# A change to a kernel

A Trainium2 kernel in Tile. Each change is traced through the code before it is run; then its result is given, and at the end why.

## The reference

~~~python
import jax, jax.numpy as jnp
from jax import lax
import numpy as np
D_MODEL = 2048
BATCH = 1
SEQ = 256
DEPTH = 2
N_MEM = 256
NUM_MIXERS = 2
N_A = (DEPTH + 1) // 2
N_B = DEPTH // 2
MIX_WIDTH = (3 * D_MODEL) // 4
XA_HEADS = 4
XA_WIDTH = D_MODEL - MIX_WIDTH
XA_DIM = XA_WIDTH // XA_HEADS
HGRN_HEAD_DIM = 128
HGRN_HEADS = MIX_WIDTH // HGRN_HEAD_DIM
GLA_HEADS = 4
GLA_KEY_WIDTH = MIX_WIDTH // 2
GLA_DK = GLA_KEY_WIDTH // GLA_HEADS
GLA_DV = MIX_WIDTH // GLA_HEADS
GLA_GATE_RANK = 16
GLA_GATE_NORMALIZER = 16.0
CHUNK = 64
D_FF = ((8 * D_MODEL // 3 + 255) // 256) * 256
EPS = 1e-6
HGRN_IN = 4 * MIX_WIDTH + XA_WIDTH
GLA_IN = 2 * GLA_KEY_WIDTH + 2 * MIX_WIDTH + GLA_GATE_RANK + XA_WIDTH
kernel_name = "hgrn2_gla_interleaved_memxattn_trunk"
def _rmsnorm(x, gain):
    xf = x.astype(jnp.float32)
    y = xf * lax.rsqrt(jnp.mean(xf * xf, axis=-1, keepdims=True) + EPS)
    return (y * gain.astype(jnp.float32)).astype(x.dtype)
def _split_heads(t, n_heads):
    return t.reshape(t.shape[:-1] + (n_heads, t.shape[-1] // n_heads))
def _chunk_gated_linear_attention(q, k, v, log_a):
    b, t, h, dk = q.shape
    dv = v.shape[-1]
    n = t // CHUNK
    def to_chunks(u):
        return u.reshape(b, n, CHUNK, h, u.shape[-1]).transpose(1, 0, 3, 2, 4)
    mask = jnp.tril(jnp.ones((CHUNK, CHUNK), dtype=bool))
    def step(state, inp):
        qc, kc, vc, gc = inp
        cum = jnp.cumsum(gc, axis=2)
        inter = jnp.einsum('bhtd,bhde->bhte', qc * jnp.exp(cum), state)
        diff = cum[:, :, :, None, :] - cum[:, :, None, :, :]
        decay = jnp.exp(jnp.where(mask[:, :, None], diff, -jnp.inf))
        scores = jnp.einsum('bhtd,bhsd,bhtsd->bhts', qc, kc, decay)
        intra = jnp.einsum('bhts,bhse->bhte', scores, vc)
        last = cum[:, :, -1, :]
        new_state = jnp.exp(last)[..., None] * state + jnp.einsum(
            'bhsd,bhse->bhde', kc * jnp.exp(last[:, :, None, :] - cum), vc)
        return new_state, inter + intra
    s0 = jnp.zeros((b, h, dk, dv), jnp.float32)
    _, out = lax.scan(step, s0, (to_chunks(q), to_chunks(k), to_chunks(v), to_chunks(log_a)))
    return out.transpose(1, 0, 3, 2, 4).reshape(b, t, h, dv)
def _gated_head_norm(o, gain, gate_raw, n_heads):
    of = o * lax.rsqrt(jnp.mean(o * o, axis=-1, keepdims=True) + EPS) * gain.astype(jnp.float32)
    gate = jax.nn.silu(_split_heads(gate_raw.astype(jnp.float32), n_heads))
    y = of * gate
    return y.reshape(y.shape[:2] + (n_heads * y.shape[-1],))
def _hgrn2_mixer(hn, w_in, lb, onorm):
    f32 = jnp.float32
    proj = hn @ w_in
    q, f, i, g, xq = jnp.split(proj, [MIX_WIDTH, 2 * MIX_WIDTH, 3 * MIX_WIDTH, 4 * MIX_WIDTH], axis=-1)
    f = lb + (1.0 - lb) * jax.nn.sigmoid(f.astype(f32))
    log_f = jnp.log(f)
    k = 1.0 - f
    q = jax.nn.silu(q.astype(f32))
    o = _chunk_gated_linear_attention(
        _split_heads(q, HGRN_HEADS), _split_heads(k, HGRN_HEADS),
        _split_heads(i.astype(f32), HGRN_HEADS), _split_heads(log_f, HGRN_HEADS))
    y = _gated_head_norm(o, onorm, g, HGRN_HEADS)
    return y.astype(hn.dtype), xq
def _gla_mixer(hn, w_in, w_gk, b_gk, onorm):
    f32 = jnp.float32
    proj = hn @ w_in
    kw, w, r = GLA_KEY_WIDTH, MIX_WIDTH, GLA_GATE_RANK
    q, k, v, g, gk_low, xq = jnp.split(
        proj, [kw, 2 * kw, 2 * kw + w, 2 * kw + 2 * w, 2 * kw + 2 * w + r], axis=-1)
    log_a = jax.nn.log_sigmoid((gk_low @ w_gk + b_gk).astype(f32)) / GLA_GATE_NORMALIZER
    q = q.astype(f32) * (GLA_DK ** -0.5)
    o = _chunk_gated_linear_attention(
        _split_heads(q, GLA_HEADS), _split_heads(k.astype(f32), GLA_HEADS),
        _split_heads(v.astype(f32), GLA_HEADS), _split_heads(log_a, GLA_HEADS))
    y = _gated_head_norm(o, onorm, g, GLA_HEADS)
    return y.astype(hn.dtype), xq
def _memory_attention(xq, mem_n, w_kv):
    f32 = jnp.float32
    k, v = jnp.split(mem_n @ w_kv, 2, axis=-1)
    q = _split_heads(xq, XA_HEADS).astype(f32)
    k = _split_heads(k, XA_HEADS).astype(f32)
    v = _split_heads(v, XA_HEADS).astype(f32)
    s = jnp.einsum('bthd,bmhd->bhtm', q, k) * (XA_DIM ** -0.5)
    p = jax.nn.softmax(s, axis=-1)
    o = jnp.einsum('bhtm,bmhd->bthd', p, v)
    return o.reshape(o.shape[:2] + (XA_WIDTH,)).astype(xq.dtype)
def setup_inputs(seed: int = 0) -> dict:
    key = jax.random.key(seed)
    ks = jax.random.split(key, 20)
    f32 = jnp.float32
    def nrm(k, shape, scale):
        return jax.random.normal(k, shape, f32) * scale
    def gain(k, shape):
        return 1.0 + 0.02 * jax.random.normal(k, shape, f32)
    return {
        "x": jax.random.normal(ks[0], (BATCH, SEQ, D_MODEL), f32),
        "mem": jax.random.normal(ks[1], (BATCH, N_MEM, D_MODEL), f32),
        "norm_mix": gain(ks[2], (DEPTH, D_MODEL)),
        "norm_ffn": gain(ks[3], (DEPTH, D_MODEL)),
        "norm_mem": gain(ks[4], (D_MODEL,)),
        "norm_final": gain(ks[5], (D_MODEL,)),
        "hgrn_w_in": nrm(ks[6], (N_A, D_MODEL, HGRN_IN), D_MODEL ** -0.5),
        "hgrn_lb_logits": nrm(ks[7], (N_A, MIX_WIDTH), 0.5),
        "hgrn_onorm": gain(ks[8], (N_A, HGRN_HEAD_DIM)),
        "gla_w_in": nrm(ks[9], (N_B, D_MODEL, GLA_IN), D_MODEL ** -0.5),
        "gla_w_gk": nrm(ks[10], (N_B, GLA_GATE_RANK, GLA_KEY_WIDTH), GLA_GATE_RANK ** -0.5),
        "gla_b_gk": nrm(ks[11], (N_B, GLA_KEY_WIDTH), 0.01),
        "gla_onorm": gain(ks[12], (N_B, GLA_DV)),
        "w_mem_kv": nrm(ks[13], (DEPTH, D_MODEL, 2 * XA_WIDTH), D_MODEL ** -0.5),
        "w_out": nrm(ks[14], (DEPTH, D_MODEL, D_MODEL), D_MODEL ** -0.5),
        "w_gate_up": nrm(ks[15], (DEPTH, D_MODEL, 2 * D_FF), D_MODEL ** -0.5),
        "w_down": nrm(ks[16], (DEPTH, D_FF, D_MODEL), D_FF ** -0.5),
    }
def reference(x, mem, norm_mix, norm_ffn, norm_mem, norm_final,
              hgrn_w_in, hgrn_lb_logits, hgrn_onorm,
              gla_w_in, gla_w_gk, gla_b_gk, gla_onorm,
              w_mem_kv, w_out, w_gate_up, w_down):
    mem_n = _rmsnorm(mem, norm_mem)
    cs = jnp.cumsum(jax.nn.softmax(hgrn_lb_logits.astype(jnp.float32), axis=0), axis=0)
    lbs = cs - cs[0:1]
    h = x
    for layer in range(DEPTH):
        hn = _rmsnorm(h, norm_mix[layer])
        j = layer // NUM_MIXERS
        if layer % NUM_MIXERS == 0:
            y, xq = _hgrn2_mixer(hn, hgrn_w_in[j], lbs[j], hgrn_onorm[j])
        else:
            y, xq = _gla_mixer(hn, gla_w_in[j], gla_w_gk[j], gla_b_gk[j], gla_onorm[j])
        xa = _memory_attention(xq, mem_n, w_mem_kv[layer])
        h = h + jnp.concatenate([y, xa], axis=-1) @ w_out[layer]
        hn = _rmsnorm(h, norm_ffn[layer])
        gate, up = jnp.split(hn @ w_gate_up[layer], 2, axis=-1)
        h = h + (jax.nn.silu(gate) * up) @ w_down[layer]
    return _rmsnorm(h, norm_final)
_drawn_inputs = setup_inputs
def setup_inputs(seed=0):
    import zlib
    import numpy as np
    out = dict(_drawn_inputs(seed))
    spreads = {}
    factors = {'norm_ffn': 2.727,
     'norm_mem': 8.0,
     'norm_final': 7.528,
     'hgrn_onorm': 4.132,
     'gla_b_gk': 25.355,
     'gla_onorm': 40.937}
    for name, (base, spread) in spreads.items():
        noise = np.random.default_rng([zlib.crc32(name.encode()), seed]).standard_normal(out[name].shape)
        drawn = base * np.exp(spread * noise) if base else spread * noise
        out[name] = __import__('jax').numpy.asarray(drawn.astype(out[name].dtype))
    for name, factor in factors.items():
        out[name] = (out[name] * factor).astype(out[name].dtype)
    return out
~~~

## The kernel

This version passes the check below. Parts that the changes do not touch are left out, as marked.

~~~python
from contextlib import ExitStack
import numpy as np
import concourse.bass as bass
import concourse.tile as tile
from concourse import mybir
from concourse._compat import with_exitstack
F32 = mybir.dt.float32
F32R = mybir.dt.float32r
BF16 = mybir.dt.bfloat16
U8 = mybir.dt.uint8
AF = mybir.ActivationFunctionType
ALU = mybir.AluOpType
AX = mybir.AxisListType
P = 128
T = 256
NT = T // P
D = 2048
KT = D // P
NQ = KT // 4
MIX = 1536
XA = 512
XH = 4
DFF = 5632
GR = 16
DK = 192
DV = 384
EPS = 1e-6
LEVELS = (1, 2, 4, 8, 16, 32, 64)
@with_exitstack
def trunk_kernel(ctx: ExitStack, tc: tile.TileContext, x, mem, norm_mix, norm_ffn, norm_mem,
                 norm_final, hgrn_w_in, hgrn_lb_logits, hgrn_onorm, gla_w_in, gla_w_gk,
                 gla_b_gk, gla_onorm, w_mem_kv, w_out, w_gate_up, w_down, c_ident, c_mask, out):
    nc = tc.nc
    const = ctx.enter_context(tc.tile_pool(name="const", bufs=1))
    wts = ctx.enter_context(tc.tile_pool(name="wts", bufs=1))
    away = ctx.enter_context(tc.tile_pool(name="away", bufs=1, space=bass.MemoryType.DRAM))
    opp = ctx.enter_context(tc.tile_pool(name="opp", bufs=8))
    work = ctx.enter_context(tc.tile_pool(name="work", bufs=1))
    small = ctx.enter_context(tc.tile_pool(name="small", bufs=4))
    psum = ctx.enter_context(tc.tile_pool(name="psum", bufs=8, space=bass.MemoryType.PSUM))
    def bank(name):
        return psum.tile([P, 512], F32, tag="bank", name=name)
    mm_ps = aux_ps = bank
    ident = const.tile([P, P], F32, name="ident")
    nc.scalar.dma_start(out=ident, in_=c_ident)
    mem_v = mem[0].rearrange("(t p) d -> p t d", p=P)
# ... lines 47 to 55 stand in the diff
    prow = work.tile([P, P], F32, tag="scx", name="prow")
    nc.gpsimd.memset(prow, 0.0)
    h = const.tile([P, NT, D], F32, name="h")
    mask = const.tile([P, len(LEVELS) + 1, 64], U8, name="mask")
    mhalf = const.tile([P, 32], F32, name="mhalf")
# ... lines 61 to 66 stand in the diff
    g_mix = [pv[:, 0:16], pv[:, 16:32]]
    g_ffn = [pv[:, 32:48], pv[:, 48:64]]
    g_mem = gm
    g_ho = pv[:, 76:77]
    b_gk = [pv[:, 77:81], pv[:, 81:85]]
    g_go = pv[:, 85:88]
    lbt = const.tile([P, 4, 12], F32, name="lbt")
    lb = lbt[:, 2, :]
    oml = lbt[:, 3, :]
    def load_x(i):
        x_v = x[0].rearrange("(t p) d -> p t d", p=P)
        nc.sync.dma_start(out=h[:, :, i * 512:(i + 1) * 512], in_=x_v[:, :, i * 512:(i + 1) * 512])
    def load_params():
        rows = (
            (0, norm_mix.rearrange("l (k p) -> (l k) p", p=P)),
            (32, norm_ffn.rearrange("l (k p) -> (l k) p", p=P)),
            (64, hgrn_lb_logits[0].rearrange("(k p) -> k p", p=P)),
            (76, hgrn_onorm),
            (85, gla_onorm[0].rearrange("(k p) -> k p", p=P)),
        )
        for r0, src in rows:
            nc.sync.dma_start(out=prow[r0:r0 + src.shape[0], :], in_=src)
        bgk = gla_b_gk[0].rearrange("(h c) -> h c", c=DK)
        nc.sync.dma_start(out=prow[77:81, :], in_=bgk[:, 0:P])
        nc.sync.dma_start(out=prow[81:85, 0:DK - P], in_=bgk[:, P:DK])
        maskf = work.tile([P, len(LEVELS) + 1, 64], F32, tag="Q", name="maskf")
        nc.sync.dma_start(out=maskf, in_=c_mask)
        pp = aux_ps("pp")
        nc.tensor.transpose(out=pp[:, 0:P], in_=prow, identity=ident)
        nc.vector.tensor_copy(pv, pp[:, 0:P])
        nc.gpsimd.tensor_copy(mask, maskf)
        lg = pv[:, 64:76]
        nc.vector.tensor_tensor(out=lbt[:, 0, :], in0=lg, in1=lg, op=ALU.subtract)
        nc.scalar.activation(out=lbt[:, 1, :], in_=lbt[:, 0, :], func=AF.Exp)
        nc.vector.reciprocal(out=lbt[:, 2, :], in_=lbt[:, 1, :])
        nc.vector.tensor_tensor(out=lbt[:, 1, :], in0=lbt[:, 1, :], in1=lbt[:, 2, :], op=ALU.mult)
        nc.vector.tensor_tensor(out=lb, in0=lbt[:, 1, :], in1=lbt[:, 1, :], op=ALU.subtract)
        nc.vector.tensor_scalar(out=oml, in0=lb, scalar1=-1.0, scalar2=1.0, op0=ALU.mult, op1=ALU.add)
    class Engine:
        kept = False
        def __init__(self, engine):
            self.engine = engine
            self.last = self.hold = None
        def __getattr__(self, name):
            func = getattr(self.engine, name)
            def issue(*args, **kwargs):
                ins = func(*args, **kwargs)
                if Engine.kept:
                    tc.keep_in_program_order(ins)
                elif self.hold:
                    tc.add_manual_dep(ins.ins, self.hold, mybir.DependencyInfo(
                        mybir.DependencyClass.NoSync, mybir.DependencyReason.DATA), reason="held")
                self.hold, self.last = None, ins.ins.name
                return ins
            return issue
    pe, ve, ac = Engine(nc.tensor), Engine(nc.vector), Engine(nc.scalar)
    def here():
        return [(e, e.last) for e in (ve, ac)]
    def held(behind, func, *args):
        for e, last in behind:
            e.hold = last
        return func(*args)
    waiting = []
    def due(key, work):
        waiting.append((key, len(waiting), work))
        waiting.sort(key=lambda w: w[0])
    def mark(key):
        while waiting and waiting[0][0] <= key:
            waiting.pop(0)[2]()
    def rstd(ss, n, dim, name):
        v = small.tile([P, 8], F32, tag="rv", name=f"{name}_v")
        r = small.tile([P, 8], F32, tag="rr", name=f"{name}_r")
        ve.tensor_scalar(out=v[:, 0:n], in0=ss, scalar1=1.0 / dim, scalar2=EPS, op0=ALU.mult, op1=ALU.add)
        nc.gpsimd.tensor_tensor(out=r[:, 0:n], in0=v[:, 0:n], in1=mhalf[:, 0:n], op=ALU.pow)
        return r
    def square_sum(src, acc, name):
        junk = work.tile([P, 512], BF16, tag="junk", name=f"junk_{name}")
        ac.activation(out=junk[:, 0:src.shape[1]], in_=src, func=AF.Square, accum_out=acc)
    class Quad:
# ... lines 146 to 150 left out
        def put(self, k, n, ps, gain=None):
            ho = self.h[:, k:k + n, :].rearrange("p k t -> p (k t)")
            lo = self.l[:, k:k + n, :].rearrange("p k t -> p (k t)")
            if gain is None:
                ac.activation(out=ho, in_=ps, func=AF.Copy)
                ve.tensor_tensor(out=lo, in0=ps, in1=ho.bitcast(F32), op=ALU.subtract)
            else:
                ac.activation(out=ho, in_=ps, func=AF.Copy, scale=gain)
# ... lines 159 to 178 left out
    def later(*pieces):
        pending.extend(pieces)
# ... lines 181 to 191 left out
    def new_raw():
        i = n_w[0]
        n_w[0] += 1
        return i, wts.tile([P, 4, 512], F32, tag="raw", name=f"raw{i}", bufs=3)
    def split(src, name, by=2):
# ... lines 197 to 201 left out
        for k in range(0, n, by):
            j = min(k + by, n)
            ac.copy(out=both[:, 0, k:j, 0:m], in_=src[:, k:j, :])
# ... lines 205 to 207 left out
    def weights(w, k0, nk, c0, n):
        i, raw = new_raw()
        m = 1 if i == 0 else nk
        for j in range(0, nk, m):
            nc.sync.dma_start(out=raw[:, j:j + m, 0:n],
                              in_=w[(k0 + j) * P:(k0 + j + m) * P, c0:c0 + n].rearrange("(k p) c -> p k c", p=P))
        return [p for k in range(0, nk, 2) for p in split(raw[:, k:k + 2, 0:n], f"{i}_{k}", 1 if i == 0 else 2)]
    def project(quads, order, w, c0, n, name, parts=None, prep=None, by_tile=None, onto=None, key=None):
# ... lines 216 to 218 left out
            groups = [([qi], range(NT)) for qi in range(len(order))]
        else:
            groups = [(range(len(order)), [t]) for t in range(NT)]
        got = {}
        for qis, ts in groups:
            for qi in qis:
                q = order[qi]
                if prep:
                    prep(q)
                if qi not in got:
                    got[qi] = weights(w, 4 * q, 4, c0, n)
                    if key is not None:
                        mark(key + qi)
                    if onto and qi == 0:
                        for t in range(NT):
                            ac.copy(out=ps[0][t], in_=onto(t))
                for k, (hi, lo) in enumerate(got[qi]):
                    if key is None and (k == 2 or (k == 0 and qi > 0)):
                        step()
                    first = qi == 0 and k == 0 and not onto
                    last = qi == len(order) - 1 and k == 3
                    for t in ts:
                        xh, xl = quads[q].x(k, t)
                        for i, (o, m) in enumerate(parts):
                            acc = ps[i][t][:, 0:m]
                            free = dict(skip_group_check=True) if onto else {}
                            pe.matmul(acc, xh, hi[:, o:o + m], start=first, stop=False, **free)
                            pe.matmul(acc, xh, lo[:, o:o + m], start=False, stop=False, **free)
                            pe.matmul(acc, xl, hi[:, o:o + m], start=False, stop=last, **free)
            if by_tile is not None:
                by_tile(ts[0], ps[0][ts[0]])
        return ps if len(parts) > 1 else ps[0]
    PAIRS = "SSOSSOSB"
    HOMES = (("hq", "hq"),) * 4 + (("F", "K"), ("T", "sc"), ("Q", None), ("v", "gate"))
    FACTORS = {"S": ("x10", "x00", "x01", "x11", "s", "d0", "u", "z"), "O": ("x10", "x00", "x01", "x11", "d0", "d1"),
               "B": ("x10", "x00", "x01", "x11", "s", "d0", "u", "z", "d1")}
    class Forms:
        def __init__(self, p, name):
            self.kind = PAIRS[p]
            self.names = FACTORS[self.kind]
            n = len(self.names)
            th, tl = HOMES[p]
            if tl is None:
                both = work.tile([P, 2, n, P], F32R, tag=th, name=f"{name}hl")
                self.h, self.l = both[:, 0], both[:, 1]
            else:
                pool = opp if th == "hq" else work
                self.h = pool.tile([P, n, P], F32R, tag=th, name=f"{name}h")
                self.l = pool.tile([P, n, P], F32R, tag=tl, name=f"{name}l")
            self.name = name
        def get(self, name):
            i = self.names.index(name)
            return self.h[:, i, :], self.l[:, i, :]
        def put(self, ps, gains):
            g = work.tile([P, 8, P], F32, tag="stg", name=f"{self.name}g", bufs=2)
            for k in range(2):
                ac.activation(out=g[:, 2 * k:2 * k + 2, :], in_=ps[:, 2 * k * P:(2 * k + 2) * P].rearrange(
                    "p (a t) -> p a t", t=P), func=AF.Copy, scale=gains[k])
            tt = ve.tensor_tensor
            def parts(i, j, n):
                ac.copy(out=self.h[:, i:i + n, :], in_=g[:, j:j + n, :])
                tt(out=self.l[:, i:i + n, :], in0=g[:, j:j + n, :], in1=self.h[:, i:i + n, :].bitcast(F32), op=ALU.subtract)
            if self.kind == "O":
                tt(out=g[:, 4:6, :], in0=g[:, 1:3, :], in1=g[:, 0:4:3, :], op=ALU.subtract)
                parts(0, 0, 6)
                return
            ve.scalar_tensor_tensor(out=g[:, 4, :], in0=g[:, 0, :], scalar=-1.0, in1=g[:, 3, :],
                                           op0=ALU.mult, op1=ALU.subtract)
            tt(out=g[:, 5, :], in0=g[:, 1, :], in1=g[:, 0, :], op=ALU.subtract)
            tt(out=g[:, 6, :], in0=g[:, 3, :], in1=g[:, 5, :], op=ALU.subtract)
            tt(out=g[:, 7, :], in0=g[:, 2, :], in1=g[:, 6, :], op=ALU.subtract)
            parts(0, 0, 8)
            if self.kind == "B":
                tt(out=g[:, 4, :], in0=g[:, 2, :], in1=g[:, 3, :], op=ALU.subtract)
                parts(8, 4, 1)
    TIMES = {"S": (1,) * 7, "O": (0, 2, 2, 2, 2, 0, 0), "H": (0, 2, 2, 2, 1, 0, 1)}
    def load_pair(raw, w, p, c0, c1, n):
# ... lines 296 to 301 stand in the diff
                              in_=w[2 * p * P:(2 * p + 2) * P, c:c + n].rearrange("(k p) c -> p k c", p=P))
    def seven(i, raw, between=None):
        n = raw.shape[2]
        tt = ve.tensor_tensor
        b00, = split(raw[:, 0:1, :], f"{i}a")
        b11, b10 = split(raw[:, 2:4, :], f"{i}b")
        if between:
            between()
        tt(out=raw[:, 0:2, :], in0=raw[:, 0:4:2, :], in1=raw[:, 1:2, :].broadcast_to([P, 2, n]), op=ALU.subtract)
        tt(out=raw[:, 2, :], in0=raw[:, 2, :], in1=raw[:, 0, :], op=ALU.add)
        tt(out=raw[:, 3, :], in0=raw[:, 3, :], in1=raw[:, 2, :], op=ALU.subtract)
        t5, t7 = split(raw[:, 0:2, :], f"{i}c")
        t6, t4 = split(raw[:, 2:4, :], f"{i}d")
        return {1: ("x00", b00), 2: ("x01", b10), 3: ("z", b11), 4: ("x11", t4), 5: ("s", t5), 6: ("u", t6), 7: ("d0", t7)}
    def further(g):
        tt = ve.tensor_tensor
        ve.scalar_tensor_tensor(out=g[:, 4, :], in0=g[:, 1, :], scalar=-1.0, in1=g[:, 3, :], op0=ALU.mult, op1=ALU.subtract)
        tt(out=g[:, 5, :], in0=g[:, 0, :], in1=g[:, 1, :], op=ALU.subtract)
        tt(out=g[:, 6, :], in0=g[:, 3, :], in1=g[:, 5, :], op=ALU.subtract)
        tt(out=g[:, 7, :], in0=g[:, 2, :], in1=g[:, 6, :], op=ALU.subtract)
    class Pair:
        MORE = ("s", "d0", "u", "z")
        def __init__(self, name, more):
            self.main = opp.tile([P, 2, 4, P], F32R, tag="hq", name=f"{name}x")
            self.more = opp.tile([P, 2, 4, P], F32R, tag="tq", name=f"{name}m") if more else None
            self.name = name
        def x(self, k, t):
            return self.main[:, 0, 2 * k + t, :], self.main[:, 1, 2 * k + t, :]
        def get(self, name):
            if name in self.MORE:
                i = self.MORE.index(name)
                return self.more[:, 0, i, :], self.more[:, 1, i, :]
            return self.x(int(name[2]), int(name[1]))
        def put(self, ps, gains):
            v = ps.rearrange("p (a t) -> p a t", t=P)
            if self.more is None:
                for k in range(2):
                    a = slice(2 * k, 2 * k + 2)
                    ac.activation(out=self.main[:, 0, a, :], in_=v[:, a, :], func=AF.Copy, scale=gains[k])
                    ve.scalar_tensor_tensor(out=self.main[:, 1, a, :], in0=v[:, a, :], scalar=gains[k],
                                                   in1=self.main[:, 0, a, :].bitcast(F32), op0=ALU.mult, op1=ALU.subtract)
                return
            g = work.tile([P, 8, P], F32, tag="stg", name=f"{self.name}g", bufs=2)
            for k in range(2):
                a = slice(2 * k, 2 * k + 2)
                ac.activation(out=g[:, a, :], in_=v[:, a, :], func=AF.Copy, scale=gains[k])
            further(g)
            for part, j in ((self.main, 0), (self.more, 4)):
                ac.copy(out=part[:, 0], in_=g[:, j:j + 4, :])
                ve.tensor_tensor(out=part[:, 1], in0=g[:, j:j + 4, :], in1=part[:, 0].bitcast(F32), op=ALU.subtract)
    class Pairs:
        def __init__(self, a, b):
            self.pairs = a, b
        def x(self, k, t):
            return self.pairs[k // 2].x(k % 2, t)
    class More:
        def __init__(self, quad, j, tag, name):
            self.x = lambda k, t: quad.x(2 * j + k, t)
            a = slice(2 * j, 2 * j + 2)
            g = work.tile([P, 8, P], F32, tag="stg", name=f"{name}g", bufs=2)
            ve.tensor_tensor(out=g[:, 0:4, :], in0=quad.h[:, a, :].bitcast(F32).rearrange("p k (t c) -> p (k t) c", c=P),
                             in1=quad.l[:, a, :].bitcast(F32).rearrange("p k (t c) -> p (k t) c", c=P), op=ALU.add)
            further(g)
            self.more = (opp if tag == "hq" else work).tile([P, 2, 4, P], F32R, tag=tag, name=f"{name}m")
            ac.copy(out=self.more[:, 0], in_=g[:, 4:8, :])
            ve.tensor_tensor(out=self.more[:, 1], in0=g[:, 4:8, :], in1=self.more[:, 0].bitcast(F32), op=ALU.subtract)
        def get(self, name):
            if name in Pair.MORE:
                i = Pair.MORE.index(name)
                return self.more[:, 0, i, :], self.more[:, 1, i, :]
            return self.x(int(name[2]), int(name[1]))
    class Half:
        def __init__(self, quads, p):
            self.x = lambda k, t: quads[p // 2].x(p % 2 * 2 + k, t)
    def project_two(pairs, plan, w, c0, c1, n, name, give, view=lambda ps: ps, onto=None, prep=None, behind=None,
                    base=0):
        ps, out = {}, []
        if any(c.isdigit() for c in plan):
            order, plan = [base + int(c) for c in plan[::2]], plan[1::2]
        else:
            sevens, plains = iter(range(len(PAIRS))), iter(range(plan.count("S"), len(PAIRS)))
            order = [next(sevens if c == "S" else plains) for c in plan]
        left = {b: plan.count("S") * (b < 8) + 2 * plan.count("-") * (b in (2, 3, 4, 8)) for b in range(1, 9)}
        def product(b, left_factor, right):
            first = b not in ps
            if first:
                ps[b] = bank(f"{name}p{b}")
            left[b] -= 1
            (xh, xl), (hi, lo) = left_factor, right
            acc = ps[b][:, 0:n]
            pe.matmul(acc, xh, hi, start=first, stop=False)
            pe.matmul(acc, xh, lo, start=False, stop=False)
            pe.matmul(acc, xl, hi, start=False, stop=left[b] == 0)
        def add(to, b, other):
            ve.tensor_tensor(out=to, in0=view(ps[b][:, 0:n]), in1=other, op=ALU.add)
        def early():
            l, r = give()
            out.extend((l(0), l(1), r(0), r(1)))
            s0, s1, e1, e0 = out
            ac.copy(out=s0, in_=view(ps[1][:, 0:n]))
            add(e1, 6, s0)
            add(s1, 7, e1)
            add(e0, 5, s1)
            add(e1, 5, e1)
            if onto:
                for to, part in zip(onto, out):
# ... lines 408 to 418 stand in the diff
                    product(b, pairs[p].get(todo[b][0]), todo[b][1])
                if last and at == len(plan) - 1:
                    early()
# ... lines 422 to 428 stand in the diff
                early()
            for k, (lf, rt) in enumerate(((b00, b01), (b10, b11))):
                step()
                for b, t, right_factor in ((2, 0, lf), (4, 1, lf), (8, 1, rt), (3, 0, rt)):
                    if b == 8 and len(pending) > MANY:
                        step()
                    product(b, pairs[p].x(k, t), right_factor)
        for to, b in zip(out, (2, 4, 3, 8)):
            add(to, b, to)
    def project_halves(forms, kinds, w, c0, c1, name, key, keep):
        left = {b: sum(TIMES[kind][b - 1] for kind in kinds) for b in range(1, 8)}
        ps = {}
        def product(b, left_factor, right):
            first = b not in ps
            if first:
                ps[b] = bank(f"{name}p{b}")
            left[b] -= 1
            (xh, xl), (hi, lo) = left_factor, right
            pe.matmul(ps[b], xh, hi, start=first, stop=False)
            pe.matmul(ps[b], xh, lo, start=False, stop=False)
            pe.matmul(ps[b], xl, hi, start=False, stop=left[b] == 0)
        for p, kind in enumerate(kinds):
            Engine.kept = keep <= p
            i, raw = new_raw()
            load_pair(raw, w, p, c0, c1, 512)
            x = forms[p].get
            last = p == len(PAIRS) - 1
            if kind == "S":
                todo = seven(i, raw, lambda: mark(key + p))
                for b in (1, 2, 6, 7, 5, 4, 3) if last else (1, 3, 2, 5, 7, 6, 4):
                    product(b, x(todo[b][0]), todo[b][1])
            else:
                b00, b01 = split(raw[:, 0:2, :], f"{i}a")
                mark(key + p)
                b11, b10 = split(raw[:, 2:4, :], f"{i}b")
                todo = [[(2, "x00", b00), (5, "x10", b01), (4, "x10", b00), (3, "d0", b01)]]
                if kind == "O":
                    todo.append([(2, "x01", b10), (5, "x11", b11), (4, "x11", b10), (3, "d1", b11)])
                else:
                    ve.tensor_tensor(out=raw[:, 3, :], in0=raw[:, 3, :], in1=raw[:, 2, :], op=ALU.subtract)
                    e1, = split(raw[:, 3:4, :], f"{i}c")
                    todo.append([(2, "x01", b10), (3, "x01", b11), (7, "x11", b11), (4, "x11", e1)])
                todo = [m for ms in zip(*todo) for m in ms] if last else todo[0] + todo[1]
                for b, f, right in todo:
                    product(b, x(f), right)
            step()
        return ps
    SEVEN = 3
    MANY = 12
    def h_quad(hq, q, gain, ss, name, queue=later, sevens=SEVEN):
        for t in range(NT):
            square_sum(h[:, t, q * 512:(q + 1) * 512], ss[:, t, q:q + 1], f"{name}{q}{t}")
        def turn():
            both = []
            for p in (2 * q, 2 * q + 1):
                both.append(Pair(f"{name}{p}", p < sevens))
                ps = transposes([lambda t, c=(2 * p + k) * P: h[:, t, c:c + P] for k in range(2)], f"tp_{name}{p}")
                both[-1].put(ps, [gain[:, 2 * p + k:2 * p + k + 1] for k in range(2)])
            hq[q] = Pairs(*both)
            hq.setdefault("pairs", {}).update({2 * q: both[0], 2 * q + 1: both[1]})
        queue(turn)
    def h_forms(forms, n, gain, ss, name):
        for t in range(NT):
            square_sum(h[:, t, n * 512:(n + 1) * 512], ss[:, t, n:n + 1], f"{name}{n}{t}")
        def turn(p):
            forms[p] = Forms(p, f"{name}{p}")
            ps = aux_ps(f"tp_{name}{p}")
            turns(ps, [h[:, t, (2 * p + k) * P:(2 * p + k + 1) * P] for t, k in ((1, 0), (0, 0), (0, 1), (1, 1))])
            forms[p].put(ps, [gain[:, 2 * p + k:2 * p + k + 1] for k in range(2)])
        later(lambda: turn(2 * n), lambda: turn(2 * n + 1))
    def h_scale(ss, name):
        red = small.tile([P, NT], F32, tag="hred", name=f"{name}_red")
        ve.reduce_sum(out=red, in_=ss, axis=AX.X)
        return rstd(red, NT, D, name)
    def new_ss(name):
        return small.tile([P, NT, NQ], F32, tag="hss", name=name)
    def add_h(ps, c0, n):
        for t in range(NT):
            hs = h[:, t, c0:c0 + n]
            ve.tensor_tensor(out=hs, in0=ps[t][:, 0:n], in1=hs, op=ALU.add)
    MEM = ("0-1-2-4-3-6-5S7-", "0-1-2-4-3S5S6-7-")
    def more_of(quads, p, tag, name, behind=None):
        pairs = quads["pairs"]
        pairs[p] = held(behind, More, quads[p // 2], p % 2, tag, name) if behind else More(quads[p // 2], p % 2, tag, name)
    def quad_pairs(quads):
        quads["pairs"] = {p: Half(quads, p) for p in range(len(PAIRS))}
# ... lines 515 to 520 stand in the diff
        if q not in seen:
            if q > 0:
                load_mem(q)
            memq[q] = make_quad(Quad("tq", f"mem{q}"), lambda k, t: mtok[q][:, t, k * P:(k + 1) * P],
                                lambda k: g_mem[:, 4 * q + k:4 * q + k + 1])
            for p in (2 * q, 2 * q + 1):
                if f"{p}S" in MEM[0]:
# ... lines 528 to 537 stand in the diff
        return rstd(mred, NT, D, "rm")
    kT, vm = [], []
    for l in range(2):
        kv = side([P, 2, XH * T], f"kv{l}")
        kT.append(kv[:, 0, :].rearrange("p (h t) -> p h t", t=T))
        vm.append(kv[:, 1, :].rearrange("p (m c) -> p m c", c=XA))
        ks = work.tile([P, NT, XA], F32, tag="stg", name=f"ks{l}", bufs=2)
        project_two(memq["pairs"], MEM[l], w_mem_kv[l], 0, XA, XA, f"m{l}",
                    lambda: [lambda t: ks[:, t, :], lambda t: vm[l][:, t, :]], prep=prep_mem if l == 0 else None)
        if l == 0:
            later(*[lambda p=p: more_of(memq, p, "hq", f"mem{p}") for p in range(len(PAIRS))
                    if f"{p}S" in MEM[1] and f"{p}S" not in MEM[0]])
            rm = mem_scale()
            load_params()
            hq, ss, first_turns = {}, new_ss("ss_x"), []
            for q in range(NQ):
                h_quad(hq, q, g_mix[0], ss, "hx", later if q > 1 else first_turns.append)
        for d in (ks, vm[l]):
            for t in range(NT):
                ac.activation(out=d[:, t, :], in_=d[:, t, :], func=AF.Copy, scale=rm[:, t:t + 1])
        def turn_keys(l=l, ks=ks):
            for j in range(2):
                tp = transposes([lambda t, c=2 * j + i: ks[:, t, c * P:(c + 1) * P] for i in range(2)], f"tk{l}{j}")
                ve.tensor_copy(kT[l][:, 2 * j:2 * j + 2, :].rearrange("p h t -> p (h t)"), tp)
        later(turn_keys)
    kv_out = away.tile([P, 2, XH * T], F32, name="kv_out")
    later(lambda: nc.scalar.dma_start(out=kv_out, in_=kv))
    def attention(l, ps, r, yq):
        xs = work.tile([P, NT, XA], F32, tag="stg", name=f"xs{l}", bufs=2)
        for t in range(NT):
            for c0, src in ps[t]:
                ac.activation(out=xs[:, t, c0:c0 + src.shape[1]], in_=src, func=AF.Copy, scale=r[:, t:t + 1])
        scale = float(P) ** -0.5
        st = {}
        def turn_queries():
            st["xT"] = xT = work.tile([P, XH, T], F32, tag="Q", name=f"xT{l}")
            for j in range(2):
                tp = transposes([lambda t, c=2 * j + i: xs[:, t, c * P:(c + 1) * P] for i in range(2)], f"tx{l}{j}")
                ve.tensor_copy(xT[:, 2 * j:2 * j + 2, :].rearrange("p h t -> p (h t)"), tp)
        def softmax(t):
            xT = st["xT"]
            prob = st["prob", t] = work.tile([P, XH, T], F32, tag="FK"[t], name=f"prob{l}{t}")
            mx, nb, sm, rs = [small.tile([P, XH], F32, tag=tg, name=f"{tg}{l}{t}") for tg in ("mx", "nb", "sm", "rs")]
            for j in range(2):
                sp = aux_ps(f"as{l}{t}{j}")
                for i in range(2):
                    pe.matmul(sp[:, i * T:(i + 1) * T], xT[:, 2 * j + i, t * P:(t + 1) * P],
                                     kT[l][:, 2 * j + i, :], start=True, stop=True)
                ve.tensor_reduce(out=mx[:, 2 * j:2 * j + 2], in_=sp.rearrange("p (h m) -> p h m", h=2),
                                        axis=AX.X, op=ALU.max)
                ve.tensor_scalar(out=nb[:, 2 * j:2 * j + 2], in0=mx[:, 2 * j:2 * j + 2],
                                        scalar1=-scale, scalar2=None, op0=ALU.mult)
                for i in range(2):
                    c = 2 * j + i
                    ac.activation(out=prob[:, c, :], in_=sp[:, i * T:(i + 1) * T], func=AF.Exp,
                                         scale=scale, bias=nb[:, c:c + 1], accum_out=sm[:, c:c + 1])
            ve.reciprocal(out=rs, in_=sm)
            for c in range(XH):
                ve.tensor_scalar(out=prob[:, c, :], in0=prob[:, c, :],
                                        scalar1=rs[:, c:c + 1], scalar2=None, op0=ALU.mult)
        def turn_probs(m):
            pT = st["pT", m] = work.tile([P, XH, T], F32, tag=("T", "sc")[m], name=f"pT{l}{m}")
            for j in range(2):
                tp = transposes([lambda t, c=2 * j + i: st["prob", t][:, c, m * P:(m + 1) * P] for i in range(2)],
                                f"ap{l}{m}{j}")
                ve.tensor_copy(pT[:, 2 * j:2 * j + 2, :].rearrange("p h t -> p (h t)"), tp)
        def mix():
            quad = yq[3] = Quad("tq", f"y{l}_3")
            for j in range(2):
                op = aux_ps(f"ao{l}{j}")
                for i in range(2):
                    c = 2 * j + i
                    for m in range(2):
                        pe.matmul(op[:, i * T:(i + 1) * T], vm[l][:, m, c * P:(c + 1) * P],
                                         st["pT", m][:, c, :], start=m == 0, stop=m == 1)
                quad.put(2 * j, 2, op)
        later(turn_queries, None, lambda: softmax(0), lambda: softmax(1), None,
              lambda: turn_probs(0), lambda: turn_probs(1), mix)
    def decays(st, F, name):
# ... lines 617 to 619 left out
        at = 0
        for m in LEVELS[:-1]:
            tv = st["T"][m].rearrange("p (b o) -> p b o", o=2)
            nb = n * T // (2 * m)
            st["T"][2 * m] = tots[:, at:at + nb]
            ve.tensor_tensor(out=st["T"][2 * m], in0=tv[:, :, 0], in1=tv[:, :, 1], op=ALU.mult)
            at += nb
    def put_queries(st, Q, n0, n, ps, scale):
# ... lines 628 to 630 left out
        ac.activation(out=qv[:, :, :, 0], in_=v[:, :, :, 0], func=AF.Copy, scale=scale)
        for i in range(n):
            ac.activation(out=Q[:, 1, n0 + i, :].rearrange("p (b o m) -> p b o m", o=2, m=2)[:, :, 1, :],
# ... lines 634 to 636 left out
    def gated_scores(st, heads, name):
        nh = len(heads)
        ng = NT * nh
        def place(at, cols, i, ps, m):
            rows, n = ps.shape[0], at.shape[1]
            nb = 64 // m
            ve.copy_predicated(
                out=at[0:rows].rearrange("p g (b o m) -> p g b o m", o=2, m=m)[:, :, :, cols, :],
# ... lines 645 to 689 left out
        def across():
# ... lines 691 to 695 left out
            ac.copy(out=scx.rearrange("p a t -> p (a t)"), in_=px[:, 0:nh * P])
# ... lines 697 to 705 left out
    def hgrn_group(w, g, hq, r, yq):
        st = {}
        def stages(plan, *what):
            dst = []
            def give():
                for c0, name, func in what:
# ... lines 712 to 716 left out
            for d, (c0, name, func) in zip(dst, what):
                for t in range(NT):
                    ac.activation(out=d[:, t, :], in_=d[:, t, :], func=func, scale=r[:, t:t + 1])
# ... lines 720 to 763 left out
    def gla_pair(w, pr, dec, decay, hq, r, yq):
        kw = MIX // 2
        st = {}
        def turn_k():
            decays(st, dec[pr], f"g{pr}")
            K = st["K"] = work.tile([P, 4, T], F32, tag="K", name=f"GK{pr}")
            for j in range(2):
                tp = transposes([lambda t, i=i: ks[:, t, j, i * P:(i + 1) * P] for i in range(2)], f"tgk{pr}{j}")
                ac.copy(out=K[:, 2 * j:2 * j + 2, :].rearrange("p h t -> p (h t)"), in_=tp)
# ... lines 773 to 804 left out
        for d in dst:
            for t in range(NT):
                ac.activation(out=d[:, t, :, 0:DK], in_=d[:, t, :, 0:DK], func=AF.Copy, scale=r[:, t:t + 1])
# ... lines 808 to 813 left out
        for a in range(2):
# ... lines 815 to 820 left out
            for dst, func in ((gate[a], AF.Silu), (v[a], AF.Copy)):
                for t in range(NT):
                    ac.activation(out=dst[:, t, :], in_=dst[:, t, :], func=func, scale=r[:, t:t + 1])
            later(None, None, lambda a=a: read(a), None, lambda a=a: turn_y(a))
    def gla(hq, r, yq):
# ... lines 826 to 838 left out
        for t in range(NT):
            ac.activation(out=low[:, t, 0:GR], in_=psx[0][t][:, 0:GR], func=AF.Copy, scale=r[:, t:t + 1])
# ... lines 841 to 845 left out
        def decay(pr):
            F = dec[pr] = work.tile([P, 4, T], F32, tag="F", name=f"GF{pr}")
            ab = work.tile([P, 4, T], F32, tag="stg", name=f"ab{pr}", bufs=2)
            for a in range(2):
# ... lines 850 to 854 left out
                for j in range(2):
                    zs = zp[:, j * T:(j + 1) * T]
                    bz = b_gk[j][:, hd:hd + 1]
                    ac.activation(out=ab[:, 2 * a + j, :], in_=zs, func=AF.Abs, bias=bz)
# ... lines 859 to 862 left out
            ac.activation(out=abf, in_=abf, func=AF.Exp, scale=-1.0)
            ac.activation(out=abf, in_=abf, func=AF.Ln, bias=1.0)
            ve.tensor_tensor(out=Ff, in0=Ff, in1=abf, op=ALU.subtract)
            ac.activation(out=Ff, in_=Ff, func=AF.Exp, scale=1.0 / 16.0)
# ... lines 867 to 872 left out
    WHEN = (dict(sums=101, gate=101, turn=((102, 103), (104, 105)), back=(13, 101)),
            dict(sums=10, gate=12, turn=((12, 100), (12, 100)), back=(100, 101)),
            dict(sums=10, gate=12, turn=((12, 101), (12, 101)), back=(100, 101)),
            dict(sums=10, gate=11, turn=((13, 101), (13, 101)), back=(13, 101)))
    def ffn(l, forms, r, after, tail=None):
        sq = {}
        def up_block(b):
# ... lines 880 to 883 left out
            def sums():
# ... lines 885 to 887 left out
                ac.copy(out=e0, in_=ps[1])
# ... lines 889 to 891 left out
            def gate():
                e, s = got["e"], got["s"]
                for t in range(NT):
                    ac.activation(out=s[:, t, :], in_=s[:, t, :], func=AF.Silu, scale=r[:, t:t + 1])
# ... lines 896 to 908 left out
        def down(i, n, key, back):
# ... lines 910 to 920 left out
            def give_back():
                for t in range(NT):
                    ac.copy(out=hs[:, t, :], in_=ps[t])
# ... lines 924 to 937 left out
        for plan in ENDS[l]:
# ... lines 939 to 943 left out
            def give():
                parts.extend(work.tile([P, NT, 512], F32, tag="stg", name=f"fd{l}_{n + i}s", bufs=2) for i in range(2))
# ... lines 946 to 957 left out
    for l in range(2):
# ... lines 959 to 965 left out
        def y_done():
            flush()
            turned[:] = [here()]
# ... lines 969 to 975 left out
        def give():
            parts.extend(work.tile([P, NT, 512], F32, tag="stg", name=f"wo{l}_{n}s", bufs=2) for n in range(2))
# ... lines 978 to 990 left out
        else:
# ... lines 992 to 1004 left out
            def tail(t, ps):
# ... lines 1006 to 1011 left out
                for c0, c1 in ((0, 512), (1024, 1536), (512, 1024), (1536, D)):
                    hs = h[:, t, c0:c1]
                    if c0 == 1024:
                        ac.activation(out=hs, in_=hs, func=AF.Copy, scale=r[:, 0:1])
                    elif c1 < D:
# ... lines 1017 to 1020 left out
                    (nc.scalar if c0 >= 1024 else nc.sync).dma_start(out=out_v[:, t, c0:c1], in_=hs)
# ... lines 1022 to 1052 left out
~~~

## The check

Each version is built for the chip and then run in the instruction-level simulator with its race detector on. The run must end, and the outputs must be finite and agree with the reference within bounds. A version can fail by a data race, a semaphore race, a deadlock, NaN or inf, wrong values, a read of memory that it has not written, or a refusal by the build. The simulator fills memory that was never written with NaN and refuses most reads of bytes that still belong to an earlier tile. Tile gives a tile its slot at its first write; tiles of one tag take their slots in the order in which the code first writes them, while other ready work may be reordered; a deadlock over slots is found when the kernel is built.

## Change 1, to the kernel above

~~~diff
--- before.py
+++ after.py
@@ -47,9 +47,9 @@
     mtok = []
     for q, tg in enumerate(("F", "K", "Q", "sc")):
         mtok.append(work.tile([P, NT, 512], F32, tag=tg, name=f"mtok{q}"))
-    def load_mem(q):
-        nc.sync.dma_start(out=mtok[q], in_=mem_v[:, :, q * 512:(q + 1) * 512])
-    load_mem(0)
+    def load_mem(q, c0=0, c1=512):
+        nc.sync.dma_start(out=mtok[q][:, :, c0:c1], in_=mem_v[:, :, q * 512 + c0:q * 512 + c1])
+    load_mem(0, 0, 256)
     mrow = work.tile([P, P], F32, tag="T", name="mrow")
     nc.gpsimd.memset(mrow, 0.0)
     nc.sync.dma_start(out=mrow[0:KT, :], in_=norm_mem.rearrange("(k p) -> k p", p=P))
@@ -61,6 +61,8 @@
     nc.vector.memset(mhalf, -0.5)
     gm = const.tile([P, KT], F32, name="gm")
     pm = aux_ps("pm")
+    for i in range(8):
+        nc.tensor.matmul(pm[:, P:2 * P], prow, prow, start=True, stop=True)
     nc.tensor.transpose(out=pm[:, 0:P], in_=mrow, identity=ident)
     nc.vector.tensor_copy(gm, pm[:, 0:KT])
     pv = const.tile([P, P], F32, name="pv")
@@ -296,6 +298,8 @@
         if n_w[0] == 1:
             for k, j, c in ((0, 0, c0), (0, 1, c1), (1, 3, c0), (1, 2, c1)):
                 nc.sync.dma_start(out=raw[:, j, 0:n], in_=w[(2 * p + k) * P:(2 * p + k + 1) * P, c:c + n])
+                if k == 0 and c == c1:
+                    load_mem(0, 256, 512)
             return
         for j, c in ((slice(0, 4, 3), c0), (slice(1, 3), c1)):
             nc.sync.dma_start(out=raw[:, j, 0:n],
@@ -408,11 +412,14 @@
                     ve.tensor_tensor(out=to, in0=to, in1=part, op=ALU.add)
                 out[:] = onto
         for at, (p, kind) in enumerate(zip(order, plan)):
+            i, raw = new_raw()
+            if i == 0:
+                load_pair(raw, w, p, c0, c1, n)
             if prep:
                 prep(at)
-            i, raw = new_raw()
+            if i > 0:
+                load_pair(raw, w, p, c0, c1, n)
             if kind == "S":
-                load_pair(raw, w, p, c0, c1, n)
                 todo = held(behind, seven, i, raw[:, :, 0:n]) if behind else seven(i, raw[:, :, 0:n])
                 last = at == plan.rindex("S")
                 for b in (1, 6, 7, 5, 2, 4, 3) if last else (3, 2, 1, 5, 7, 6, 4):
@@ -422,7 +429,6 @@
                 elif len(pending) > MANY:
                     step()
                 continue
-            load_pair(raw, w, p, c0, c1, n)
             b00, b01 = split(raw[:, 0:2, 0:n], f"{i}a", 2 if i else 1)
             b11, b10 = split(raw[:, 2:4, 0:n], f"{i}b")
             if at > 0 and at == plan.rindex("S") + 1:
@@ -515,6 +521,8 @@
     memq = {}
     quad_pairs(memq)
     def prep_mem(at):
+        if at == 2:
+            begun.extend(here())
         seen = [int(c) // 2 for c in MEM[0][:2 * at:2]]
         p = int(MEM[0][2 * at])
         q = p // 2
@@ -528,10 +536,13 @@
                     later(None, lambda p=p: more_of(memq, p, "hq", f"mem{p}"))
         if at >= 4:
             load_x(at - 4)
+    begun = []
     def mem_scale():
         mss = small.tile([P, NT, 4], F32, tag="mss", name="mss", bufs=1)
         for q in range(NQ):
             for t in range(NT):
+                if q == 0:
+                    ac.hold = dict(begun)[ac]
                 square_sum(mtok[q][:, t, :], mss[:, t, q:q + 1], f"m{q}{t}")
         mred = small.tile([P, NT], F32, tag="mred", name="mred", bufs=1)
         ve.reduce_sum(out=mred, in_=mss, axis=AX.X)
~~~

### Trace

1. The diff, hunk by hunk.
 - `load_mem` gains `c0, c1`. The first call loads only columns 0:256 of `mtok[0]` (tag "F").
 - Eight fp32 matmuls go into `pm[:, P:2 * P]` (tag "bank") with `prow` (tag "scx") as both operands.
 - In `load_pair`, on the `n_w[0] == 1` path, `load_mem(0, 256, 512)` is issued on the sync queue.
 - In `project_two`, `new_raw()` moves above `prep(at)`. `load_pair` runs before prep for `i == 0` and after prep for `i > 0`. The two old `load_pair` calls go.
 - `prep_mem` records `here()` into `begun` at `at == 2`. `mem_scale` sets `ac.hold` before the two square sums of q = 0.

2. First half load. `out=mtok[q][:, :, c0:c1]` with 0, 0, 256 is [128, 2, 256]. The source `mem_v[:, :, 0:256]` has the same shape. The other calls, `load_mem(q)` with q = 1..3, take the defaults and move 512 columns as before. The two halves together cover 0:512 of both token tiles.

3. Is the second half issued exactly once? In `load_pair` the loop has (k, j, c) = (0,0,c0), (0,1,c1), (1,3,c0), (1,2,c1). With c0 = 0 and c1 = XA = 512, `k == 0 and c == c1` holds only for the second entry. The guard `n_w[0] == 1` holds only after one `new_raw`, so it needs this to be the first weight tile. The loop `for l in range(2)` over `project_two(memq["pairs"], MEM[l], ...)` makes the first printed call, and `new_raw` there returns i = 0 and leaves `n_w[0]` = 1. One issue, with source `mem_v[:, :, 256:512]`.

4. Does a read of columns 256:512 come before that write? At at = 0, `MEM[0]` gives p = 0, kind "-", q = 0. `prep_mem(0)` calls `make_quad` with `mtok[q][:, t, k * P:(k + 1) * P]`, where k = 2, 3 read 256:512. If prep still ran first, that would be a read of NaN bytes. The new order is `i, raw = new_raw()`, then `if i == 0: load_pair(...)`, then `prep(at)`. So the write is traced before the read and Tile gives the read its wait. The full-row reads in `square_sum(mtok[q][:, t, :], ...)` come later still. The question closes on `if i == 0: load_pair`.

5. Are all weight tiles still loaded before use? For at = 0: i = 0, loaded before prep, read by `split(raw[:, 0:2, 0:n], ...)`. For at = 3 (p = 4, "-"): i = 3, the `i > 0` branch loads after prep and before both splits. For at = 7 (p = 7, "-"): i = 7, the same. For at = 6 (p = 5, "S"): the load is before `seven`. Exactly one of the branches runs for every i, so no load is doubled or missing. `load_pair(raw, w, p, c0, c1, n)` has the same arguments as before.

6. Could early `new_raw` disturb the three "raw" slots? A tile gets its slot at its first write, not at `wts.tile`. For i > 0 the first write still follows prep, so the first-write order is raw0, raw1, raw2, raw3. raw3 takes a slot when raw0's readers, all traced at at = 0, are done. For i = 0 the slot is free. `prep_mem` makes no raw tile in its printed lines. Some prep passed at lines 959 to 1004 is left out, but at i > 0 its position against the loads is unchanged. No cycle is visible.

7. Sync queue order. The traced order is now mem half 0, norm_mem row, raw0 piece 0, raw0 piece 1, mem half 1, raw0 pieces 2 and 3. None of these waits on a slot release: they are the first tenants of "F", "T" and "raw". Later, `load_mem(q)` for q > 0 comes before raw(i) as before. The Trainium skill's DMA page says that two DMAs on one queue are not ordered in completion. That is harmless here because the halves of `mtok[0]` are disjoint, and a reader waits on whichever halves it overlaps.

8. The warm-up matmuls, operands. `prow` is [128, 128] F32, so lhsT and rhs both have K = 128, and the output is 128 fp32 columns, 512 bytes, inside one bank. `nc.gpsimd.memset(prow, 0.0)` writes all of it, and it stands just above `h` and `mask`, before the matmuls. So 0 × 0 gives 0 and no NaN. SBUF operands and PSUM output are legal for TensorE.

9. The warm-up matmuls, effect on `pm`. Does `start=True` in the same bank harm the transpose? The Trainium skill's PSUM page says that the first-matmul flag clears written bits over the bank and quadrants, not data. Each of the eight starts and stops its own group, and no group is open when `transpose(out=pm[:, 0:P])` comes. That transpose overwrites 0:128, and the only reader, `tensor_copy(gm, pm[:, 0:KT])`, reads 0:16. Columns 128:256 are never read.
 Could the copy collide with a matmul in the bank? The TensorE page says matmuls complete in program order, and the copy waits for the transpose, the last of the nine. The eight writes are on one engine over one region with full-array tiles, not different row tiles, so they do not collide.

10. `prow` is rewritten later by `load_params` DMAs, rows 0 to 87. Those are traced after the matmul reads, so a write-after-read wait is generated. The rows were zeroed before and the matmuls change nothing in them, so `transpose(out=pp[:, 0:P], in_=prow, ...)` sees the same data as before.

11. The hold. Is `begun` bound and filled when used? `begun = []` stands after `def prep_mem` but before the `project_two` call, and the closure looks it up at call time. prep runs for at = 0..7, so at = 2 fills it once with `(ve, last), (ac, last)`. By then `ac.copy` in the splits of at = 0 and 1 has set `ac.last` to an instruction name, so it is not None. `dict(begun)[ac]` hashes an `Engine`. Special methods are looked up on the class, so `__getattr__` does not interfere and the identity hash works.

12. Can the hold close a cycle? Each q = 0 `square_sum` issues one `ac.activation`, which takes `self.hold` and clears it. The edge goes from that activation back to a ScalarE instruction traced at about at = 1, on the same engine. That older instruction depends on nothing in `mem_scale`. The "junk" slot (one buffer) is first written by m00, then m01, in traced order, and the held pair only starts later. The tiles it keeps alive, `mtok[0]` in "F", are released after work that does not wait on F's next tenant. `Engine.kept` is False there, so the `elif` branch is the one taken. The edge is NoSync, but it carries no data: the data waits on `mtok[0]` are separate.

13. Space: no tile is added or enlarged, and `pm` keeps its bank.

14. Weighing. No fault was found. The riskiest new access is the transposition of `mtok[0]` columns 256:512 in `prep_mem(0)`, whose bytes now arrive through `load_pair`. It is closed by `if i == 0: load_pair(...)` standing above `prep(at)`. Next is the zero matmul in the bank of `pm`, closed by the full memset of `prow` and the finished groups. The forecast is a pass with unchanged values.

Verdict before the run: it passes the check (chance of passing: 93 in 100).

### Result

The version passed the check.

## Why change 1 passed

A near version produced NaN or inf:

~~~text
NonfiniteError: tp_mem0h_1071_118 has 32768 nan elements, 100%
~~~

From that version to this one:

~~~diff
--- before.py
+++ after.py
@@ -413,9 +413,12 @@
                 out[:] = onto
         for at, (p, kind) in enumerate(zip(order, plan)):
+            i, raw = new_raw()
+            if i == 0:
+                load_pair(raw, w, p, c0, c1, n)
             if prep:
                 prep(at)
-            i, raw = new_raw()
+            if i > 0:
+                load_pair(raw, w, p, c0, c1, n)
             if kind == "S":
-                load_pair(raw, w, p, c0, c1, n)
                 todo = held(behind, seven, i, raw[:, :, 0:n]) if behind else seven(i, raw[:, :, 0:n])
                 last = at == plan.rindex("S")
@@ -427,5 +430,4 @@
                     step()
                 continue
-            load_pair(raw, w, p, c0, c1, n)
             b00, b01 = split(raw[:, 0:2, 0:n], f"{i}a", 2 if i else 1)
             b11, b10 = split(raw[:, 2:4, 0:n], f"{i}b")
~~~

The place most likely to break was columns 256:512 of `mtok[0]`. `load_mem(0, 0, 256)` writes only the first half. The second half is written by `load_mem(0, 256, 512)` inside `load_pair`, under `if n_w[0] == 1`. The first `prep_mem` call turns all four 128-column pieces through `mtok[q][:, t, k * P:(k + 1) * P]`, and k = 2 and 3 read 256:512. Tile builds dependencies from the order in which the code traces accesses, so the write must be traced first. `if i == 0: load_pair(raw, w, p, c0, c1, n)` above `prep(at)` does that, with `new_raw()` moved up so that `n_w[0]` is already 1.

In the near version `load_pair` stood after `prep(at)`; for the first plan entry, a "-", it was the call just above `b00, b01 = split(...)`. The reads were traced before any write of that half, and the simulator's NaN fill reached `tp_mem0h_1071_118`. The reported 32768 elements equal 128 × 256, likely one k piece over both token tiles; the message names no source columns. The deciding rule is trace order, from the code and Tile's tracking, and the NaN fill is the checker's.

The trace in hindsight. Step 4 decided it: it named the NaN read that would follow if prep still ran first, and the near version's run shows it. Recounted, step 5's plan holds (at = 3 is p = 4, at = 6 is p = 5 with "S", at = 7 is p = 7), as do step 7's queue order and step 10's rows 0 to 87. Step 4 relied on `make_quad`, whose body is left out. Step 12 asserted without a quoted line that releasing `mtok[0]` never waits on the next "F" tenant; the clean build settles that no slot deadlock arises. The pass also settles the `begun` lookup and the zero matmuls in the simulator; the chip was not run.

To carry over. When a load is split and one part is moved into a helper, check that the helper call is traced before the first reader of that part, including any counter such as `n_w[0]` that guards it.
